# A change to a kernel

A Trainium2 kernel in Tile. Each change is traced through the code before it is run; then its result is given, and at the end why.

## The inputs

From the reference program:

~~~python
D_MODEL = 1024
BATCH = 1
SEQ = 1024
DEPTH = 2
N_MIXERS = 2
D_TOK = 3 * D_MODEL // 4
D_MEM = D_MODEL - D_TOK
HG_EXPAND = 128
HG_HEADS = D_TOK // HG_EXPAND
HG_VDIM = D_TOK // HG_HEADS
HG_CHUNK = 64
GM_CHUNK = 128
GM_GROUPS = 6
GM_GDIM = D_TOK // GM_GROUPS
MEM_LEN = 256
MEM_HEADS = 4
MEM_HDIM = D_MEM // MEM_HEADS
D_FF = -(-8 * D_MODEL // (3 * 256)) * 256
N_A = (DEPTH + 1) // 2
N_B = DEPTH // 2
EPS = 1e-6
kernel_name = "hybrid_hgrn2_gmlp_memxattn"
_first_inputs = setup_inputs
_narrow_inputs = setup_inputs
_drawn_inputs = setup_inputs
def setup_inputs(seed: int = 0) -> dict:
    key = jax.random.key(seed)
    ks = jax.random.split(key, 20)
    f32 = jnp.float32
    def nrm(k, shape, s):
        return jax.random.normal(k, shape, f32) * s
    return {
        "x": nrm(ks[0], (BATCH, SEQ, D_MODEL), 1.0),
        "mem": nrm(ks[1], (BATCH, MEM_LEN, D_MODEL), 1.0),
        "mix_norm": 1.0 + nrm(ks[2], (DEPTH, D_MODEL), 0.02),
        "mem_norm": 1.0 + nrm(ks[3], (DEPTH, D_MODEL), 0.02),
        "w_mem_kv": nrm(ks[4], (DEPTH, D_MODEL, 2 * D_MEM), D_MODEL ** -0.5),
        "w_out": nrm(ks[5], (DEPTH, D_TOK + D_MEM, D_MODEL), (D_TOK + D_MEM) ** -0.5),
        "hg_w_in": nrm(ks[6], (N_A, D_MODEL, 4 * D_TOK + D_MEM), D_MODEL ** -0.5),
        "hg_lb": nrm(ks[7], (DEPTH + 1, D_TOK), 0.5),
        "hg_onorm": 1.0 + nrm(ks[8], (N_A, D_TOK), 0.02),
        "gm_w_in": nrm(ks[9], (N_B, D_MODEL, 2 * D_TOK + D_MEM), D_MODEL ** -0.5),
        "gm_ln_g": 1.0 + nrm(ks[10], (N_B, D_TOK), 0.02),
        "gm_ln_b": nrm(ks[11], (N_B, D_TOK), 0.02),
        "gm_ws": nrm(ks[12], (N_B, GM_GROUPS, GM_CHUNK, GM_CHUNK), GM_CHUNK ** -0.5),
        "gm_bs": 1.0 + nrm(ks[13], (N_B, GM_GROUPS, GM_CHUNK), 0.02),
        "ffn_norm": 1.0 + nrm(ks[14], (DEPTH, D_MODEL), 0.02),
        "w_ffn_in": nrm(ks[15], (DEPTH, D_MODEL, 2 * D_FF), D_MODEL ** -0.5),
        "w_ffn_out": nrm(ks[16], (DEPTH, D_FF, D_MODEL), D_FF ** -0.5),
        "final_norm": 1.0 + nrm(ks[17], (D_MODEL,), 0.02),
    }
def setup_inputs(seed=0):
    import zlib
    import numpy as np
    out = dict(_first_inputs(seed))
    spreads = {}
    factors = {'mem_norm': 8.0,
     'hg_onorm': 5.107,
     'gm_ln_g': 8.0,
     'gm_ln_b': 8.0,
     'gm_bs': 6.528,
     'ffn_norm': 2.962,
     'final_norm': 2.87}
    for name, (base, spread) in spreads.items():
        noise = np.random.default_rng([zlib.crc32(name.encode()), seed]).standard_normal(out[name].shape)
        drawn = base * np.exp(spread * noise) if base else spread * noise
        out[name] = __import__('jax').numpy.asarray(drawn.astype(out[name].dtype))
    for name, factor in factors.items():
        out[name] = (out[name] * factor).astype(out[name].dtype)
    return out
def setup_inputs(seed=0):
    out = dict(_narrow_inputs(seed))
    wider = {'gm_ln_g': 8.31, 'gm_ln_b': 8.3, 'gm_bs': 6.9, 'final_norm': 3.23}
    for name, times in wider.items():
        mean = out[name].mean()
        out[name] = (mean + times * (out[name] - mean)).astype(out[name].dtype)
    return out
def setup_inputs(seed=0):
    import zlib
    import numpy as np
    out = dict(_drawn_inputs(seed))
    spreads = {}
    factors = {}
    for name, (base, spread) in spreads.items():
        noise = np.random.default_rng([zlib.crc32(name.encode()), seed]).standard_normal(out[name].shape)
        drawn = base * np.exp(spread * noise) if base else spread * noise
        out[name] = __import__('jax').numpy.asarray(drawn.astype(out[name].dtype))
    for name, factor in factors.items():
        out[name] = (out[name] * factor).astype(out[name].dtype)
    return out
~~~

## The kernel

This version passes the check below. Parts that the changes do not touch are left out, as marked.

~~~python
from contextlib import ExitStack
import numpy as np
import concourse.bass as bass
import concourse.tile as tile
from concourse import mybir
from concourse._compat import with_exitstack
F32 = mybir.dt.float32
F32R = mybir.dt.float32r
U8 = mybir.dt.uint8
AF = mybir.ActivationFunctionType
ALU = mybir.AluOpType
AX = mybir.AxisListType
P = 128
D = 1024
S = 1024
HALF = 512
KB = D // P
D_TOK = 768
D_MEM = 256
HEADS = 6
M = 256
F_BLOCKS = 22
D_FF = F_BLOCKS * P
EPS = 1e-6
LEVELS = 7
MASKED = 5
MAIN_AHEAD = 2
LN_EXP_SET = 6
MEM_TAGS = [
    [[("f", 2)], [("q", 2)]] * 2,
    [[("k", 1)], [("pr", 4), ("pts", 2)], [("n", 14), ("n", 14)], [("pr", 4), ("pts", 2)]],
]
BESIDE = [
    [("head", 1), ("gate", 0)],
    [("head", 2), ("values", 1)],
    [("head", 3), ("gate", 1)],
    [("head", 4), ("values", 2)],
    [("head", 5), ("gate", 2)],
    [("gate", 3), ("gate", 4), ("gate", 5)],
]
ATT_STEPS = {1: 3, 3: 3, 5: 2, 6: 2, 7: 2}
MIX_STEPS = 15
AHEAD_STEP = 9
C_MIX, C_MEMN, C_FFN, C_FIN, C_ON, C_LNG, C_LNB, C_LB = 0, 16, 32, 48, 56, 62, 68, 74
N_COLS = 92
U_KV = [0, 4]
U_V0 = 8
U_HEAD = 14
U_QM = [32, 40]
U_V1 = 34
U_U = 42
U_WO = [48, 56]
U_FI = [64, 130]
U_FO = [108, 174]
N_UNITS = 196
@with_exitstack
def trunk(ctx: ExitStack, tc: tile.TileContext, xT, memT, wu, cols, wT, bs, ident_in, out):
    nc = tc.nc
    const = ctx.enter_context(tc.tile_pool(name="const", bufs=1))
    xp = ctx.enter_context(tc.tile_pool(name="xp", bufs=16))
    hp = ctx.enter_context(tc.tile_pool(name="hp", bufs=32))
    wp = ctx.enter_context(tc.tile_pool(name="wp", bufs=1))
    nrm = ctx.enter_context(tc.tile_pool(name="nrm", bufs=14))
    ps_mm = ctx.enter_context(tc.tile_pool(name="ps_mm", bufs=4, space=bass.MemoryType.PSUM))
    ps_sm = ctx.enter_context(tc.tile_pool(name="ps_sm", bufs=4, space=bass.MemoryType.PSUM))
    dram = ctx.enter_context(tc.tile_pool(name="dram", bufs=1, space=bass.MemoryType.DRAM))
    def mm_ps():
        return ps_mm.tile([P, HALF], F32, name="mm", tag="mm")
    def sm_ps():
        return ps_sm.tile([P, HALF], F32, name="sm", tag="sm")
    cl = const.tile([P, N_COLS], F32, name="cl")
    nc.sync.dma_start(out=cl, in_=cols)
    ones_d = const.tile([P, P], F32, name="ones_d")
    nc.vector.memset(ones_d, 1.0 / D)
    ones_v = const.tile([P, P], F32, name="ones_v")
    nc.vector.memset(ones_v, 1.0 / P)
    eps = const.tile([P, 1], F32, name="eps")
    nc.vector.memset(eps, EPS)
    gn = const.tile([P, C_LNG], F32, name="gn")
    nc.vector.tensor_scalar(gn, cl[:, :C_LNG], -0.5, None, op0=ALU.mult)
    def gain(c):
        return gn[:, c : c + 1]
    order = []
    order += [U_QM[0], U_QM[0] + 1, U_V0, U_V0 + 1]
    order += [U_KV[0] + i for i in range(4)] + [U_KV[1] + i for i in range(4)]
    order += [U_HEAD, U_HEAD + 1]
    for h in range(HEADS):
        for kind, n in BESIDE[h]:
            order += {
                "head": [U_HEAD + 3 * n, U_HEAD + 3 * n + 1],
                "gate": [U_HEAD + 3 * n + 2],
                "values": [U_V0 + 2 * n, U_V0 + 2 * n + 1],
            }[kind]
    order += [U_WO[0] + i for i in range(8)]
    order += [None]
    order += [U_V1 + i for i in range(6)] + [U_QM[1], U_QM[1] + 1] + [U_U + i for i in range(6)]
    order += [U_WO[1] + i for i in range(8)]
    order += [None]
    ready = {}
    state = {"n": 0, "fetched": 0}
    raws, elsewhere = {}, {}
    def fetch_unit():
        u = order[state["fetched"]]
        state["fetched"] += 1
        raws[u] = raw_tile()
        nc.sync.dma_start(out=raws[u], in_=wu[u])
    def load_unit():
        u = order[state["n"]]
        state["n"] += 1
        if u not in raws:
            fetch_unit()
        raw = raws.pop(u)
        halves = [raw[:, i * HALF : (i + 1) * HALF] for i in range(2)]
        ready[u] = [elsewhere[u](x) if u in elsewhere else wsplit(x) for x in halves]
    def raw_tile():
        return wp.tile([P, 1024], F32, name="raw", tag="raw", bufs=3)
    def wsplit(src):
        hi = wp.tile([P, HALF], F32R, name="wh", tag="wh", bufs=9)
        nc.scalar.copy(hi, src)
        lo = wp.tile([P, HALF], F32R, name="wl", tag="wl", bufs=9)
        nc.vector.tensor_tensor(lo, src, hi.bitcast(F32), op=ALU.subtract)
        return hi, lo
    def wcut(w, at, n=P):
        return cut(w[at // HALF], slice(at % HALF, at % HALF + n))
    def unit(u):
        while u not in ready:
            load_unit()
        at = min(order.index(u) + MAIN_AHEAD, len(order) - 1)
        while state["n"] <= at and order[state["n"]] is not None:
            load_unit()
        return ready[u]
    def split(src, pool=hp, tag="h"):
        bufs = {"bufs": 24} if tag == "e" else {}
        hi = pool.tile([P, HALF], F32R, name="hi", tag=tag, **bufs)
        nc.scalar.copy(hi, src)
        lo = pool.tile([P, HALF], F32R, name="lo", tag=tag, **bufs)
        nc.vector.tensor_tensor(lo, src, hi.bitcast(F32), op=ALU.subtract)
        return hi, lo
    def mm3(ps, a, b, first, last):
        (ah, al), (bh, bl) = a, b
        nc.tensor.matmul(ps, ah, bh, start=first, stop=False)
        nc.tensor.matmul(ps, ah, bl, start=False, stop=False)
        nc.tensor.matmul(ps, al, bh, start=False, stop=last)
    def cut(pair, sl):
        return pair[0][:, sl], pair[1][:, sl]
    def fm_unit(u, acts, kbs=range(KB), bank=mm_ps):
        steps = fm_steps(u, acts, kbs, bank)
        ps = next(steps)
        for _ in steps:
            pass
        return ps
    def fm_steps(u, acts, kbs=range(KB), bank=mm_ps):
        w = unit(u)
        ps = bank()
        kbs = list(kbs)
        for i, kb in enumerate(kbs):
            mm3(ps, wcut(w, kb * P), acts[kb], i == 0, i == len(kbs) - 1)
            yield ps
    def ntile(name):
        return nrm.tile([P, HALF], F32, name=name, tag="n")
    def load_log_tables():
        nc.scalar.add_instruction(
            mybir.InstLoadActFuncSet(name=nc.get_next_instruction_name(), act_func_set_id=LN_EXP_SET, ins=[], outs=[])
        )
    class Sum:
        def __init__(self, adder=None, n=HALF, reload=True, pool=nrm, tag="n", bufs=None):
            self.acc, self.tails, self.adder, self.n, self.reload = None, [], adder or nc.gpsimd, n, reload
            self.count = 0
            self.at = (pool, {"tag": tag} if bufs is None else {"tag": tag, "bufs": bufs})
        def add(self, src, last=False):
            if self.acc is None:
                sq = nrm.tile([P, HALF], F32, name="acc", tag="n")[:, : self.n]
            else:
                sq = self.at[0].tile([P, HALF], F32, name="sq", **self.at[1])[:, : self.n]
            square = nc.scalar.activation(sq, src, AF.Square)
            self.square = square if self.reload else None
            if self.acc is None:
                self.acc = sq
            elif last:
                self.tails.append(sq)
            else:
                self.count += 1
                (nc.vector if self.count > 5 else self.adder).tensor_tensor(self.acc, self.acc, sq, op=ALU.add)
        def rstd(self):
            ps = sm_ps()[:, : self.n]
            parts = [self.acc] + self.tails
            for i, x in enumerate(parts):
                nc.tensor.matmul(ps, ones_d, x, start=i == 0, stop=i == len(parts) - 1)
            return rsqrt(ps, self.square, self.n)
        def rstd_t(self):
            nt = self.n // P
            parts = [self.acc] + self.tails
            ps = sm_ps()[:, :nt]
            for t in range(nt):
                for i, x in enumerate(parts):
                    nc.tensor.matmul(
                        ps[:, t : t + 1], x[:, t * P : (t + 1) * P], ones_d[:, 0:1],
                        start=i == 0, stop=i == len(parts) - 1,
                    )
            return rsqrt(ps, None, nt)
        def piece(self, sl):
            r = Sum(nc.vector, sl.stop - sl.start, self.reload)
            r.acc = self.acc[:, sl]
            return r
    def spread(r, nt):
        rb = nrm.tile([P, HALF], F32, name="rb", tag="n")[:, : nt * P]
        nc.vector.tensor_copy(rb.rearrange("p (t f) -> p t f", f=P), r.unsqueeze(2).broadcast_to([P, nt, P]))
        ps = sm_ps()[:, : nt * P]
        for t in range(nt):
            nc.tensor.transpose(ps[:, t * P : (t + 1) * P], rb[:, t * P : (t + 1) * P], ident)
        return ps
    def rsqrt(ps, after, n=HALF):
        r = nrm.tile([P, HALF], F32, name="r", tag="n")[:, :n]
        a = nrm.tile([P, HALF], F32, name="a", tag="n")[:, :n]
        if after is not None:
            with tc.issue_after(after.ins):
                load_log_tables()
        nc.scalar.activation(r, ps, AF.Ln, bias=eps)
        nc.scalar.activation(r, r, AF.Exp, scale=-0.5)
        nc.vector.tensor_scalar(a, ps, EPS, None, op0=ALU.add)
        nc.vector.tensor_tensor(a, a, r, op=ALU.mult)
        nc.vector.tensor_tensor(a, a, r, op=ALU.mult)
        nc.vector.scalar_tensor_tensor(r, a, -3.0, r, op0=ALU.add, op1=ALU.mult)
        return r
    def normed(xt, r, col, kbs=range(KB)):
        return [pair for _, pair in normed_split([xt[kb] for kb in kbs], r, [col + kb for kb in kbs], lambda: ntile("hf"))]
    def normed_split(xs, r, cols, place, **where):
        res, before = [], None
        for x, c in zip(xs, cols):
            hf = place()
            nc.vector.scalar_tensor_tensor(hf, x, gain(c), r, op0=ALU.mult, op1=ALU.mult)
            if before is not None:
                res.append((before, split(before, **where)))
            before = hf
        return res + [(before, split(before, **where))]
    load_log_tables()
    xin = [[], []]
    def load_x(half, kb):
        t = xp.tile([P, HALF], F32, name="xin", tag="x")
        nc.sync.dma_start(out=t, in_=xT[kb, half])
        xin[half].append(t)
    for kb in range(KB):
        load_x(0, kb)
        if kb in (0, 1):
            raws[order[kb]] = raw_tile()
            state["fetched"] += 1
        if kb in (0, 1, 3, 4):
            part = slice(0, HALF) if kb < 2 else slice(HALF, 2 * HALF)
            u = order[kb % 3 if kb < 4 else 1]
            nc.sync.dma_start(out=raws[u][:, part], in_=wu[u][:, part])
    fetch_unit()
    ident = const.tile([P, P], F32, name="ident")
    for kb in range(KB):
        load_x(1, kb)
        if kb == 1:
            nc.sync.dma_start(out=ident, in_=ident_in)
    acts = [None, None]
    sums = [Sum(nc.vector, reload=False), Sum(nc.vector, reload=False)]
    def gained(half):
        acts[half] = []
        for kb in range(KB):
            x = xin[half][kb]
            hi = hp.tile([P, HALF], F32R, name="hi", tag="h")
            nc.scalar.activation(hi, x, AF.Copy, scale=gain(C_MIX + kb))
            lo = hp.tile([P, HALF], F32R, name="lo", tag="h")
            nc.vector.scalar_tensor_tensor(lo, x, gain(C_MIX + kb), hi.bitcast(F32), op0=ALU.mult, op1=ALU.subtract)
            acts[half].append((hi, lo))
            sums[half].add(x)
    def norms_in(half):
        rt = const.tile([P, 4], F32, name=f"rt{half}")
        nc.vector.tensor_copy(rt, sums[half].rstd_t())
        r = ntile("r")
        nc.scalar.copy(r, spread(rt, 4))
        return r, rt
    gained(0)
    def together(*chains):
        chains = list(chains)
        while chains:
            chains = [c for c in chains if next(c, chains) is not chains]
    kTs = [None, None]
    def attention(layer, pool, qm, b, half, into):
        both = [[], []]
        q, k = split(qm, nrm, "n"), kTs[layer]
        yield
        for tp in range(2):
            pss = [sm_ps() for _ in range(2)]
            for i in range(2):
                t = 2 * tp + i
                for n, (qx, kx) in enumerate(((0, 0), (0, 1), (1, 0))):
                    for j in range(2):
                        hd = slice(j * 64, j * 64 + 64)
                        nc.tensor.matmul(
                            pss[j][:, i * M : (i + 1) * M], q[qx][hd, t * P : (t + 1) * P],
                            k[kx][hd, b * M : (b + 1) * M], start=n == 0, stop=n == 2,
                        )
            yield
            for j, ps in enumerate(pss):
                st = pool.tile([P, 8], F32, name="st", tag="st", bufs=4)
                nc.vector.tensor_reduce(st[:, 0:2], ps.rearrange("p (i m) -> p i m", i=2), axis=AX.X, op=ALU.max)
                nc.vector.tensor_scalar(st[:, 2:4], st[:, 0:2], -0.125, None, op0=ALU.mult)
                pr = pool.tile([P, 2, M], F32, name="pr", tag="pr", bufs=4)
                for i in range(2):
                    nc.scalar.activation(
                        pr[:, i, :], ps[:, i * M : (i + 1) * M], AF.Exp, bias=st[:, 2 + i : 3 + i], scale=0.125,
                        accum_out=st[:, 4 + i : 5 + i],
                    )
                nc.vector.reciprocal(st[:, 6:8], st[:, 4:6])
                for i in range(2):
                    nc.vector.tensor_scalar(pr[:, i, :], pr[:, i, :], st[:, 6 + i : 7 + i], None, op0=ALU.mult)
                both[j].append(pr)
                yield
        turned = []
        for mb in range(2):
            for j in range(2):
                pt = sm_ps()
                for t in range(4):
                    nc.tensor.transpose(
                        pt[:, t * P : (t + 1) * P], both[j][t // 2][:, t % 2, mb * P : (mb + 1) * P], ident
                    )
                pts = ntile("pts") if mb else pool.tile([P, HALF], F32, name="pts", tag="pts", bufs=2)
                nc.scalar.copy(pts, pt)
                turned.append(pts)
                yield
        po = sm_ps()
        for mb in range(2):
            for j in range(2):
                nc.tensor.matmul(
                    po[j * 64 : j * 64 + 64, :], vm[layer][:, mb, b * P + j * 64 : b * P + j * 64 + 64], turned[2 * mb + j],
                    start=(mb == 0), stop=(mb == 1),
                )
        yield
        o = xp.tile([P, HALF], F32, name="mo", tag="x")
        nc.scalar.copy(o, po)
        into[half][6 + b] = o
    def out_proj(layer, ex, heads, x_old, k_order):
        hs = [[None] * KB, [None] * KB]
        for half in range(2):
# ... lines 338 to 341 left out
        LAG, EARLY = 5, 3
# ... lines 343 to 350 left out
        EARLY_AT = a_last - 2
        for n, (d, half) in enumerate(seq):
            t = xp.tile([P, HALF], F32, name="xn", tag="x")
# ... lines 354 to 367 left out
        first = normed_split(
            xn[0], ra, [C_FFN + layer * KB + kb for kb in range(KB)],
            lambda: ex.tile([P, HALF], F32, name="hfa", tag="e", bufs=24),
        )
        return xn, first, sums[1], quads
    class Quad:
        def __init__(self, layer, n, early=None):
# ... lines 375 to 379 left out
            if early is not None:
                r2 = [early.tile([P, HALF], F32, name="r2", tag="e", bufs=24) for _ in range(2)]
# ... lines 382 to 388 left out
        def second(self):
            r2 = raw_tile()
            nc.sync.dma_start(out=r2, in_=wu[self.u2])
            self.a["21"], self.a["22"] = r2[:, :HALF], r2[:, HALF:]
        def early_sums(self):
            a = self.a
            self.weights("4")
            nc.vector.tensor_tensor(a["22"], a["21"], a["22"], op=ALU.add)
            nc.vector.tensor_tensor(a["21"], a["11"], a["21"], op=ALU.subtract)
            nc.vector.tensor_tensor(a["11"], a["22"], a["11"], op=ALU.subtract)
            nc.vector.tensor_tensor(a["12"], a["12"], a["11"], op=ALU.subtract)
            a["5"], a["7"], a["6"], a["3"] = a["22"], a["21"], a["11"], a["12"]
        def sums(self):
            a = self.a
            a["7"] = ntile("s3")
            nc.vector.tensor_tensor(a["7"], a["11"], a["21"], op=ALU.subtract)
            nc.vector.tensor_tensor(a["21"], a["21"], a["22"], op=ALU.add)
            nc.vector.tensor_tensor(a["11"], a["21"], a["11"], op=ALU.subtract)
            nc.vector.tensor_tensor(a["12"], a["12"], a["11"], op=ALU.subtract)
            a["5"], a["6"], a["3"] = a["21"], a["11"], a["12"]
        def weights(self, names):
            for name in names:
                src = self.a[{"1": "11", "2": "12", "4": "22"}.get(name, name)]
                self.w[name] = split(src, self.early, "e") if name in self.apart else wsplit(src)
        def product(self, name, ps, acts, start=False):
            for i in range(4):
                (ah, al), (bh, bl) = cut(self.w[name], slice(i * P, (i + 1) * P)), acts[i]
                for k, (a, b) in enumerate(((ah, bh), (ah, bl), (al, bh))):
                    nc.tensor.matmul(
                        ps, a, b, start=start and i == 0 and k == 0, stop=i == 3 and k == 2, skip_group_check=True
                    )
        def head(self, acts):
            self.head1(acts)
            self.head2(acts)
        def head1(self, acts):
            self.b = mm_ps()
            self.product("1", self.b, acts["1"], True)
            self.c11 = ntile("c11")
            nc.scalar.copy(self.c11, self.b)
        def head2(self, acts, bank=mm_ps):
            a = bank()
            self.product("2", a, acts["2"], True)
            nc.vector.tensor_tensor(self.c11, a, self.c11, op=ALU.add)
        def step(self, name, acts, early=False):
            if name == "3":
                if early:
# ... lines 435 to 463 left out
    def ffn_in(layer, ex, xn, first, rest, quads, hd):
        col = C_FFN + layer * KB
        t = {"1": [first[i][1] for i in range(4)], "2": [first[4 + i][1] for i in range(4)]}
        def normed_b(kb):
            hf = ntile("hfb")
            nc.vector.scalar_tensor_tensor(hf, xn[1][kb], gain(col + kb), r, op0=ALU.mult, op1=ALU.mult)
            return hf
        def ready_b(name):
# ... lines 472 to 488 left out
            else:
# ... lines 490 to 494 left out
                t["4"] = [split(x, ex, "e") for x in t["4"]]
        def finish(n, q, gate):
            f = n // 2 * 2
            if gate is None:
                q.c21 = ntile("c21")
                for src, dst in ((q.b, q.c21), (q.c11, q.c11), (q.u, q.u), (q.p, q.p)):
                    nc.scalar.activation(dst, src, AF.Silu)
                return
            places = ((q.b, gate.c21, f + 1, 0), (q.c11, gate.c11, f, 0), (q.u, gate.u, f, 1), (q.p, gate.p, f + 1, 1))
            for src, g, block, half in places:
                nc.vector.tensor_tensor(g, src, g, op=ALU.mult)
                nc.sync.dma_start(out=hd[block, half], in_=g)
# ... lines 507 to 514 left out
        for _ in range(2):
# ... lines 516 to 532 left out
        gate = early[2]
# ... lines 534 to 544 left out
    def ffn_out(layer, ex, xn, hd, done):
        FH = F_BLOCKS // 2
        LOADS, OPS, CUT = 6, 2, 4
# ... lines 548 to 550 left out
        raw, w, h = {}, {}, {}
        sub = lambda o, a, b: nc.vector.tensor_tensor(o, a, b, op=ALU.subtract)
        def hidden(f, half, pool):
            x = pool.tile([P, HALF], F32, name="hid", **({"tag": "h"} if pool is hp else {"tag": "e", "bufs": 24}))
            nc.sync.dma_start(out=x, in_=hd[f, half])
            return x
        def rows(units, cols):
            x = raw_tile().rearrange("p (u c) -> p u c", c=HALF)
            for i, u in enumerate(units):
                nc.sync.dma_start(out=x[:, i], in_=wu[u0 + u][:, cols])
            return [x[:, i] for i in range(len(units))]
        def in_pairs(p, f, cols):
            if f % 2 == 0:
                fs = range(f, min(f + 2, FH))
                for i, r in zip(fs, rows([FH + i for i in fs], cols)):
                    raw[p, i] = r
        def load(p, f):
            if p == "1":
                s[f] = hp.tile([P, HALF], F32, name="s", tag="h")
# ... lines 570 to 611 left out
        block = {"1": (0, 1), "5": (1, 0), "6": (0, 0), "3": (0, 0), "7": (1, 0), "2": (0, 1), "4": (1, 1)}
        def product(p, f, d, start, sl=slice(0, HALF)):
            (ah, al), (bh, bl) = cut(w[p, f], slice(d * P, (d + 1) * P)), cut(h[p, f], sl)
            for k, (a, b) in enumerate(((ah, bh), (ah, bl), (al, bh))):
                nc.tensor.matmul(
                    banks[d][:, sl], a, b, start=start and f == 0 and k == 0, stop=f == FH - 1 and k == 2,
                    skip_group_check=True,
                )
        def add(p, d, total, sl=slice(0, HALF), last=False):
            db, half = block[p]
            x = xn[half][4 * db + d][:, sl]
            nc.vector.tensor_tensor(x, banks[d][:, sl], x, op=ALU.add)
            if total is not None:
                total.add(x, last)
# ... lines 626 to 629 left out
        for n, (p, f) in enumerate(steps):
# ... lines 631 to 645 left out
            if layer == 1 and p == "4" and f >= CUT:
                if f == FH - 1:
                    for _ in chain:
                        pass
                    for sl in (slice(0, 256), slice(256, HALF)):
# ... lines 651 to 655 left out
                        for _ in done(1, spread(total.rstd_t(), 2) if sl.start else total.rstd(), sl):
                            pass
                continue
            for d in range(4):
                product(p, f, d, start)
            if f == FH - 1:
                for d in range(4):
                    add(p, d, sums[block[p][1]] if p in "3724" else None)
                if p == "2":
                    chain = done(0, sums[0].rstd(), slice(0, HALF))
            if p == "4" and f > 1:
                next(chain, None)
        def second_half():
            for _ in done(1, sums[1].rstd(), slice(0, HALF)):
                pass
        return second_half
    lb = const.tile([P, HEADS], F32, name="lb")
    oml = const.tile([P, HEADS], F32, name="oml")
    lt = const.tile([P, 24], F32, name="lt")
    l3 = cl[:, C_LB : C_LB + 18].rearrange("p (r h) -> p r h", r=3)
    nc.vector.tensor_tensor(lt[:, :6], l3[:, 0], l3[:, 1], op=ALU.max)
    nc.vector.tensor_tensor(lt[:, :6], lt[:, :6], l3[:, 2], op=ALU.max)
    le = lt[:, 6:24].rearrange("p (r h) -> p r h", r=3)
    for i in range(3):
        nc.vector.tensor_tensor(le[:, i], l3[:, i], lt[:, :6], op=ALU.subtract)
    nc.scalar.activation(lt[:, 6:24], lt[:, 6:24], AF.Exp)
    nc.vector.tensor_tensor(lt[:, :6], le[:, 0], le[:, 1], op=ALU.add)
# ... lines 683 to 687 left out
    with tc.tile_pool(name="m0", bufs=1) as mp:
        vt = {}
        def v_steps(pair, halves=(0, 1)):
            ws = [unit(U_V0 + 2 * pair), unit(U_V0 + 2 * pair + 1)]
            for half in halves:
                tiles = [xp.tile([P, HALF], F32, name="v", tag="x") for _ in range(2)]
                for t in range(4):
                    ps = mm_ps()
                    for kb in range(KB):
                        mm3(
                            ps[:, :256], cut(acts[half][kb], slice(t * P, (t + 1) * P)),
                            wcut(ws[kb // 4], (kb % 4) * 256, 256), kb == 0, kb == KB - 1,
                        )
                        if kb < KB - 1:
                            yield 1
                    for j in range(2):
                        nc.scalar.activation(
                            tiles[j][:, t * P : (t + 1) * P], ps[:, j * P : (j + 1) * P], AF.Copy,
                            scale=scales[half][1][:, t : t + 1],
                        )
                    yield 1
                for j in range(2):
                    vt[2 * pair + j, half] = tiles[j]
        def v_pair(pair, halves):
            for _ in v_steps(pair, halves):
                pass
        def memory(layer):
            mh = []
            for i in range(4):
                pair = []
                where = MEM_TAGS[layer][i]
                for tag, bufs in where:
                    n = 2 * HALF // len(where)
                    t = (nrm if tag == "n" else mp).tile([P, n], F32R, name="mh", tag=tag, bufs=bufs)
                    pair += [t[:, j : j + HALF] for j in range(0, n, HALF)]
                for j in range(2):
                    sl, g = slice(j * M, (j + 1) * M), gain(C_MEMN + layer * KB + 2 * i + j)
                    nc.scalar.activation(pair[0][:, sl], mt[i][:, sl], AF.Copy, scale=g)
                    nc.vector.scalar_tensor_tensor(
                        pair[1][:, sl], mt[i][:, sl], g, pair[0][:, sl].bitcast(F32), op0=ALU.mult, op1=ALU.subtract
                    )
                mh.append(pair)
            return mh
        qm = {}
        scales = [None, None]
        for half in range(2):
            pss = [fm_unit(U_QM[0] + b, acts[half], bank=sm_ps) for b in range(2)]
            if half == 0:
                scales[0] = norms_in(0)
            r = scales[half][0]
            for b in range(2):
                t = xp.tile([P, HALF], F32, name="qm", tag="x")
                nc.vector.tensor_tensor(t, pss[b], r, op=ALU.mult)
                qm[b, half] = t
            if half == 0:
                gained(1)
                scales[1] = norms_in(1)
                mt = []
                msum = Sum(nc.vector, reload=False, pool=mp, tag="pr", bufs=4)
                for i in range(4):
                    t = xp.tile([P, HALF], F32, name="memt", tag="x")
                    nc.sync.dma_start(out=t, in_=memT[i])
                    mt.append(t)
                    msum.add(t)
            v_pair(0, [half])
        mhs = [memory(0), None]
        mps = sm_ps()[:, :2]
        for t in range(2):
            for u in range(2):
                nc.tensor.matmul(
                    mps[:, t : t + 1], msum.acc[:, u * M + t * P : u * M + (t + 1) * P], ones_d[:, 0:1],
                    start=u == 0, stop=u == 1,
                )
        mrt = const.tile([P, 2], F32, name="mrt")
        nc.vector.tensor_copy(mrt, rsqrt(mps, None, 2))
        mr = ntile("mr")[:, :M]
        nc.scalar.copy(mr, spread(mrt, 2))
        kT, vm = [], []
        kvs = dram.tile([2, P, 2, M], F32, name="kvs")
        for layer in range(2):
            mh = mhs[layer]
            if layer == 0:
                mhs[1] = memory(1)
            def macts(kb, c0, n):
                return cut(mh[kb // 2], slice((kb % 2) * M + c0, (kb % 2) * M + c0 + n))
            kt, v = (mp.tile([P, 2, M], F32, name=n, **({} if layer == 0 else {"tag": "pr", "bufs": 4})) for n in ("kt", "vm"))
            for b in range(2):
                w = unit(U_KV[layer] + b)
                ps = mm_ps()
                for kb in range(KB):
                    mm3(ps[:, :M], wcut(w, kb * P), macts(kb, 0, M), kb == 0, kb == KB - 1)
                nc.vector.tensor_tensor(kt[:, b, :], ps[:, :M], mr, op=ALU.mult)
            ws = [unit(U_KV[layer] + 2), unit(U_KV[layer] + 3)]
            for b in range(2):
                ps = mm_ps()
                for kb in range(KB):
                    mm3(
                        ps[:, :M], macts(kb, b * P, P), wcut(ws[kb // 4], (kb % 4) * M, M),
                        kb == 0, kb == KB - 1,
                    )
                nc.vector.tensor_scalar(v[:, b, :], ps[:, :M], mrt[:, b : b + 1], None, op0=ALU.mult)
            kT.append(kt)
            vm.append(v)
            if layer == 1:
                nc.sync.dma_start(out=kvs[0], in_=kt)
                nc.sync.dma_start(out=kvs[1], in_=v)
        mk = mp.tile([P, MASKED, 8, 32], U8, name="mk")
        for l in range(MASKED):
# ... lines 796 to 804 left out
            for u in range(2):
                rows = slice(64 * u, 64 * u + 64)
                nc.gpsimd.tensor_copy(
                    mk[rows, l], t[rows, 32 * u : 32 * u + 32].unsqueeze(1).broadcast_to([64, 8, 32])
                )
        id64 = mp.tile([P, 64], F32, name="id64")
        nc.vector.tensor_tensor(id64, ident[:, :64], ident[:, 64:], op=ALU.add)
        sc = mp.tile([P, 8, P], F32, name="sc")
# ... lines 813 to 815 left out
        def head_steps(h):
            f = mp.tile([P, S], F32, name="f", tag="f", bufs=2)
            q = mp.tile([P, S], F32, name="q", tag="q", bufs=2)
# ... lines 819 to 835 left out
        def gate_steps(h):
            for half in range(2):
                for i, ps in enumerate(fm_steps(U_HEAD + 3 * h + 2, acts[half])):
                    if i < KB - 1:
                        yield 2
                g = ntile("g")
                nc.vector.tensor_tensor(g, ps, scales[half][0], op=ALU.mult)
                nc.scalar.activation(g, g, AF.Silu)
                gates[h, half] = g
                gated(h, half)
                yield 2
        def gated(h, half):
            if (h, half) in gates and heads[half][h] is not None:
                o = heads[half][h]
                nc.vector.tensor_tensor(o, o, gates.pop((h, half)), op=ALU.mult)
        NC = S // P
        def head_mix(h):
            f, q = pre[h]
            k = mp.tile([P, S], F32, name="k", tag="k", bufs=1)
            nc.vector.tensor_scalar(k, f, -1.0, 1.0, op0=ALU.mult, op1=ALU.add)
            scd = mp.tile([P, NC, 64], F32, name="scd", tag="scd", bufs=1)
            def halves(ps, m, w):
                view = ps[:, : NC * w].rearrange("p (c t) -> p c t", c=NC)
                for c in range(NC):
                    for at in (0, 64):
                        yield view[at : at + m, c, :], k[:, c * P + at : c * P + at + m], slice(c * P + at, c * P + at + 64)
# ... lines 862 to 871 left out
            def scaled(l, tot):
                n = 1 << l
                nb = S // (2 * n)
                pair = tot[:, : 2 * nb].rearrange("p (b u) -> p b u", u=2)
                for dst, u in ((k, 0), (qd, 1)):
                    view = dst.rearrange("p (b u n) -> p b u n", u=2, n=n)[:, :, u, :]
                    nc.vector.tensor_tensor(
                        view, view, pair[:, :, 1 - u : 2 - u].broadcast_to([P, nb, n]), op=ALU.mult
                    )
            tot = f
            for l in range(LEVELS):
# ... lines 883 to 919 left out
                if l in (0, LEVELS - 1):
                    new = mp.tile([P, nb], F32, name=f"tot{l}", tag=f"tot{l}", bufs=1 if l == 0 else 2)
# ... lines 922 to 936 left out
            def updates(half):
# ... lines 938 to 943 left out
                for c in range(4):
                    cs, n = slice(c * P, (c + 1) * P), 4 * half + c
                    before.append(s)
                    new = mp.tile([P, P], F32, name="s", tag="s", bufs=5)
# ... lines 948 to 952 left out
            def outputs(half):
                v, po = vt[h, half], sm_ps()
                for c in range(4):
                    cs, n = slice(c * P, (c + 1) * P), 4 * half + c
                    if before[n] is not None:
                        nc.tensor.matmul(po[:, cs], before[n], qd[:, n * P : (n + 1) * P], start=True, stop=False)
                    nc.tensor.matmul(po[:, cs], v[:, cs], sc[:, n], start=before[n] is None, stop=True)
                sq = nrm.tile([P, HALF], F32, name="sq", tag="n")
                pos[half] = po, sq, nc.scalar.activation(sq, po, AF.Square)
            def normed_out(half):
                po, sq, square = pos[half]
                pm = sm_ps()
                nc.tensor.matmul(pm, ones_v, sq, start=True, stop=True)
                r = rsqrt(pm, square)
                o = vt[h, half]
                nc.vector.scalar_tensor_tensor(o, po, gain(C_ON + h), r, op0=ALU.mult, op1=ALU.mult)
                heads[half][h] = o
                gated(h, half)
# ... lines 971 to 980 left out
        def all_beside(h):
            for kind, n in BESIDE[h]:
                yield from {"head": head_steps, "gate": gate_steps, "values": v_steps}[kind](n)
        for _ in head_steps(0):
            pass
        costs = {"head": 2 * 4 * KB, "gate": 2 * 2 * KB, "values": 8 * KB}
        with tc.manual_schedule(engines={mybir.EngineType.PE}):
# ... lines 988 to 1008 left out
    xs = dram.tile([KB, 2, P, HALF], F32, name="xs")
    hd = [dram.tile([F_BLOCKS, 2, P, HALF], F32, name=f"hd{i}") for i in range(2)]
    with tc.tile_pool(name="e0", bufs=1) as ex:
# ... lines 1012 to 1014 left out
        def to_layer1(half, r, sl):
            for d in range(KB):
                nc.sync.dma_start(out=xs[d, half], in_=xn[half][d])
            nxt[half] = []
            for kb in range(KB):
                nxt[half] += normed(xn[half], r, C_MIX + KB, [kb])
                yield
        second_half = ffn_out(0, ex, xn, hd[0], to_layer1)
    acts = nxt
    heads = [[None] * KB, [None] * KB]
    with tc.tile_pool(name="m1", bufs=1) as mp:
        for k, part in enumerate((kT, vm)):
            part[1] = mp.tile([P, 2, M], F32, name=f"kv{k}")
            nc.sync.dma_start(out=part[1], in_=kvs[k])
        kTs[1] = split(kT[1].rearrange("p b m -> p (b m)"), nrm, "n")
        vz = [[mp.tile([P, D_TOK], F32, name="vz", tag="vz", bufs=8) for _ in range(4)] for _ in range(2)]
        bn = nrm.tile([P, HALF], F32, name="bn", tag="n")[:, :144].rearrange("p (t c s) -> p t c s", c=3, s=6)
        def v_part(ps, half, t, kb, w, at, n):
            mm3(ps[:, :n], cut(acts[half][kb], slice(t * P, (t + 1) * P)), wcut(w, at, n), kb == 0, kb == KB - 1)
        def v_out(ps, half, t, c, n):
            dst = vz[half][t][:, c * 256 : c * 256 + n]
            nc.scalar.activation(dst, ps[:, :n], AF.Gelu)
            for i in range(n // 256):
                nc.vector.bn_stats(bn[:, half * 4 + t, c + i, :], dst[:, i * 256 : (i + 1) * 256])
# ... lines 1039 to 1055 left out
        for half in range(2):
# ... lines 1057 to 1061 left out
        wt = mp.tile([P, HEADS, P], F32, name="wt")
        nc.sync.dma_start(out=wt, in_=wT)
        tri = nrm.tile([P, HALF], F32, name="tri", tag="n")[:, :P]
# ... lines 1065 to 1069 left out
        bg = mp.tile([P, HEADS, P], F32, name="bg")
        nc.sync.dma_start(out=bg.rearrange("p g t -> p (g t)"), in_=bs.partition_broadcast(P))
        lb128 = mp.tile([P, HEADS], F32, name="lb128")
# ... lines 1073 to 1082 left out
        for b in range(2):
            for half in range(2):
                ps = fm_unit(U_QM[1] + b, acts[half])
                t = xp.tile([P, HALF], F32, name="qm", tag="x")
                nc.scalar.copy(t, ps)
                qm[b, half] = t
        mv = mp.tile([P, 8, 2], F32, name="mv")
        for t in range(8):
            nc.vector.bn_aggr(mv[:, t, :], bn[:, t].rearrange("p c s -> p (c s)"))
        va = mp.tile([P, 8], F32, name="va")
        vr = mp.tile([P, 8], F32, name="vr")
        nc.vector.tensor_scalar(va, mv[:, :, 1], EPS, None, op0=ALU.add)
        nc.scalar.activation(vr, va, AF.Ln)
        nc.scalar.activation(vr, vr, AF.Exp, scale=-0.5)
# ... lines 1097 to 1101 left out
        for half in range(2):
# ... lines 1103 to 1107 left out
            for g in range(HEADS):
# ... lines 1109 to 1114 left out
                o = xp.tile([P, HALF], F32, name="sv", tag="x")
                nc.vector.scalar_tensor_tensor(
                    o.rearrange("p (n t) -> p n t", n=4), ps.rearrange("p (n t) -> p n t", n=4),
                    cl[:, C_LNG + g : C_LNG + g + 1], bg[:, g, :].unsqueeze(1).broadcast_to([P, 4, P]),
                    op0=ALU.mult, op1=ALU.add,
                )
                sv[half][g] = o
        def u_unit(g, half):
            ps = fm_unit(U_U + g, acts[half])
            u = nrm.tile([P, HALF], F32, name="sq", tag="n")
            nc.scalar.activation(u, ps, AF.Gelu)
            nc.vector.tensor_tensor(sv[half][g], sv[half][g], u, op=ALU.mult)
            heads[half][g] = sv[half][g]
        atts = [attention(1, mp, qm[g // 2, g % 2], g // 2, g % 2, heads) for g in range(4)]
        units = [(g, half) for g in range(HEADS) for half in range(2)]
        next(atts[0])
        with tc.manual_schedule(engines={mybir.EngineType.PE}):
            for g in range(4):
                for _ in range(6):
                    next(atts[g])
                if g < 3:
                    next(atts[g + 1])
                u_unit(*units[3 * g])
                u_unit(*units[3 * g + 1])
                for _ in range(4):
                    next(atts[g])
                u_unit(*units[3 * g + 2])
                for _ in atts[g]:
                    pass
    with tc.tile_pool(name="e1", bufs=1) as ex:
        xn, first, rest, quads = out_proj(1, ex, heads, xs, [6, 7, 0, 1, 2, 3, 4, 5])
        ffn_in(1, ex, xn, first, rest, quads, hd[1])
        def final(half, r, sl):
            for d in range(KB):
                o = xn[half][d][:, sl]
                if half == 0:
                    nc.scalar.activation(o, o, AF.Copy, scale=gain(C_FIN + d))
                    nc.gpsimd.tensor_tensor(o, o, r, op=ALU.mult)
                else:
                    nc.vector.scalar_tensor_tensor(o, o, gain(C_FIN + d), r, op0=ALU.mult, op1=ALU.mult)
                (nc.scalar if half and sl.start and d % 2 else nc.sync).dma_start(out=out[d, half, :, sl], in_=o)
                yield
        ffn_out(1, ex, xn, hd[1], final)
def _cols_unit(w, c0):
    return w[:, c0 : c0 + P].reshape(KB, P, P).transpose(1, 0, 2).reshape(P, 1024)
def _moving_units(w, c0):
    a = w[:, c0 : c0 + 256].reshape(2, 4, P, 256).transpose(0, 2, 1, 3)
    return [a[0].reshape(P, 1024), a[1].reshape(P, 1024)]
def _wide_units(w, c0):
    a = w[:, c0 : c0 + HALF].reshape(4, 2, P, HALF).transpose(0, 2, 1, 3)
    return [x.reshape(P, 1024) for x in a]
def _pack(v):
    f = {k: np.asarray(a) for k, a in v.items()}
    units = []
    for i in range(2):
        w = f["w_mem_kv"][i]
        units += [_cols_unit(w, 0), _cols_unit(w, P)] + _moving_units(w, D_MEM)
    w = f["hg_w_in"][0]
    for p in range(3):
        units += _moving_units(w, 2 * D_TOK + 256 * p)
    for h in range(HEADS):
        for part in (1, 0, 3):
            units.append(_cols_unit(w, part * D_TOK + h * P))
    units += [_cols_unit(w, 4 * D_TOK), _cols_unit(w, 4 * D_TOK + P)]
    w = f["gm_w_in"][0]
    units += _wide_units(w, D_TOK) + _moving_units(w, D_TOK + HALF)
    units += [_cols_unit(w, 2 * D_TOK), _cols_unit(w, 2 * D_TOK + P)]
    units += [_cols_unit(w, g * P) for g in range(HEADS)]
    for i in range(2):
        units += [_cols_unit(f["w_out"][i], d * P) for d in range(KB)]
    for i in range(2):
        w = f["w_ffn_in"][i]
        for j in range(F_BLOCKS):
            units += [_cols_unit(w, j * P), _cols_unit(w, D_FF + j * P)]
        units += [f["w_ffn_out"][i][j * P : (j + 1) * P] for j in range(F_BLOCKS)]
    assert len(units) == N_UNITS
    def col(a):
        return a.reshape(-1, P).T
    cols = np.concatenate(
        [col(f[n]) for n in ("mix_norm", "mem_norm", "ffn_norm", "final_norm", "hg_onorm", "gm_ln_g", "gm_ln_b", "hg_lb")],
        axis=1,
    )
    return {
        "xT": f["x"][0].T.reshape(KB, P, 2, HALF).transpose(0, 2, 1, 3),
        "memT": f["mem"][0].T.reshape(4, 2, P, M).transpose(0, 2, 1, 3).reshape(4, P, HALF),
        "wu": np.stack(units),
        "cols": cols,
        "wT": f["gm_ws"][0].transpose(2, 0, 1),
        "bs": f["gm_bs"].reshape(-1),
        "ident": np.eye(P, dtype=np.float32),
    }
def kernel(**inputs):
    import concourse.bacc as _bacc
    from concourse.bass_utils import run_bass_kernel_spmd as _run
    nc = _bacc.Bacc("TRN2", target_bir_lowering=False, num_devices=1, dynamic_dma_scratch_size=1024)
    arrays, args = {}, []
    for name, a in _pack(inputs).items():
        a = np.ascontiguousarray(a)
        arrays[f"in_{name}_dram"] = a
        args.append(nc.dram_tensor(f"in_{name}_dram", a.shape, mybir.dt.from_np(a.dtype), kind="ExternalInput").ap())
    args.append(nc.dram_tensor("out_0_dram", (KB, 2, P, HALF), F32, kind="ExternalOutput").ap())
    with tile.TileContext(nc) as tc:
        trunk(tc, *args)
    r = _run(nc, [arrays], core_ids=[0])
# ... lines 1219 to 1221 left out
~~~

## The check

Each version is built for the chip and then run in the instruction-level simulator with its race detector on. The run must end, and the outputs must be finite and agree with the reference within bounds. A version can fail by a data race, a semaphore race, a deadlock, NaN or inf, wrong values, a read of memory that it has not written, or a refusal by the build. The simulator fills memory that was never written with NaN and refuses most reads of bytes that still belong to an earlier tile. Tile gives a tile its slot at its first write; tiles of one tag take their slots in the order in which the code first writes them, while other ready work may be reordered; a deadlock over slots is found when the kernel is built.

## Change 1, to the kernel above

~~~diff
--- before.py
+++ after.py
@@ -32,15 +32,16 @@
 ]
 BESIDE = [
     [("head", 1), ("gate", 0)],
-    [("head", 2), ("values", 1)],
-    [("head", 3), ("gate", 1)],
+    [("head", 2), ("gate", 1)],
+    [("head", 3), ("gate", 2)],
     [("head", 4), ("values", 2)],
-    [("head", 5), ("gate", 2)],
-    [("gate", 3), ("gate", 4), ("gate", 5)],
+    [("head", 5), ("gate", 3)],
+    [("gate", 4), ("gate", 5)],
 ]
 ATT_STEPS = {1: 3, 3: 3, 5: 2, 6: 2, 7: 2}
 MIX_STEPS = 15
 AHEAD_STEP = 9
+WARM = 14
 C_MIX, C_MEMN, C_FFN, C_FIN, C_ON, C_LNG, C_LNB, C_LB = 0, 16, 32, 48, 56, 62, 68, 74
 N_COLS = 92
 U_KV = [0, 4]
@@ -69,7 +70,7 @@
     def sm_ps():
         return ps_sm.tile([P, HALF], F32, name="sm", tag="sm")
     cl = const.tile([P, N_COLS], F32, name="cl")
-    nc.sync.dma_start(out=cl, in_=cols)
+    nc.scalar.dma_start(out=cl, in_=cols)
     ones_d = const.tile([P, P], F32, name="ones_d")
     nc.vector.memset(ones_d, 1.0 / D)
     ones_v = const.tile([P, P], F32, name="ones_v")
@@ -81,7 +82,7 @@
     def gain(c):
         return gn[:, c : c + 1]
     order = []
-    order += [U_QM[0], U_QM[0] + 1, U_V0, U_V0 + 1]
+    order += [U_QM[0], U_QM[0] + 1] + [U_V0 + i for i in range(4)]
     order += [U_KV[0] + i for i in range(4)] + [U_KV[1] + i for i in range(4)]
     order += [U_HEAD, U_HEAD + 1]
     for h in range(HEADS):
@@ -239,15 +240,17 @@
         t = xp.tile([P, HALF], F32, name="xin", tag="x")
         nc.sync.dma_start(out=t, in_=xT[kb, half])
         xin[half].append(t)
+    def half_unit(i, j):
+        u = order[i]
+        if u not in raws:
+            raws[u] = raw_tile()
+            state["fetched"] += 1
+        part = slice(j * HALF, (j + 1) * HALF)
+        nc.sync.dma_start(out=raws[u][:, part], in_=wu[u][:, part])
     for kb in range(KB):
         load_x(0, kb)
-        if kb in (0, 1):
-            raws[order[kb]] = raw_tile()
-            state["fetched"] += 1
-        if kb in (0, 1, 3, 4):
-            part = slice(0, HALF) if kb < 2 else slice(HALF, 2 * HALF)
-            u = order[kb % 3 if kb < 4 else 1]
-            nc.sync.dma_start(out=raws[u][:, part], in_=wu[u][:, part])
+        if kb in (0, 2, 3, 4):
+            half_unit(*((0, 0), None, (1, 0), (0, 1), (1, 1))[kb])
     fetch_unit()
     ident = const.tile([P, P], F32, name="ident")
     for kb in range(KB):
@@ -256,22 +259,26 @@
             nc.sync.dma_start(out=ident, in_=ident_in)
     acts = [None, None]
     sums = [Sum(nc.vector, reload=False), Sum(nc.vector, reload=False)]
-    def gained(half):
-        acts[half] = []
-        for kb in range(KB):
+    def gained(half, kbs=range(KB)):
+        acts[half] = acts[half] or []
+        for kb in kbs:
             x = xin[half][kb]
             hi = hp.tile([P, HALF], F32R, name="hi", tag="h")
             nc.scalar.activation(hi, x, AF.Copy, scale=gain(C_MIX + kb))
             lo = hp.tile([P, HALF], F32R, name="lo", tag="h")
             nc.vector.scalar_tensor_tensor(lo, x, gain(C_MIX + kb), hi.bitcast(F32), op0=ALU.mult, op1=ALU.subtract)
             acts[half].append((hi, lo))
+    def squared(half):
+        for x in xin[half]:
             sums[half].add(x)
-    def norms_in(half):
+    def roots_in(half):
         rt = const.tile([P, 4], F32, name=f"rt{half}")
         nc.vector.tensor_copy(rt, sums[half].rstd_t())
+        return rt
+    def spread_in(rt):
         r = ntile("r")
         nc.scalar.copy(r, spread(rt, 4))
-        return r, rt
+        return r
     gained(0)
     def together(*chains):
         chains = list(chains)
@@ -708,9 +715,6 @@
                     yield 1
                 for j in range(2):
                     vt[2 * pair + j, half] = tiles[j]
-        def v_pair(pair, halves):
-            for _ in v_steps(pair, halves):
-                pass
         def memory(layer):
             mh = []
             for i in range(4):
@@ -730,26 +734,84 @@
             return mh
         qm = {}
         scales = [None, None]
-        for half in range(2):
-            pss = [fm_unit(U_QM[0] + b, acts[half], bank=sm_ps) for b in range(2)]
-            if half == 0:
-                scales[0] = norms_in(0)
-            r = scales[half][0]
+        spare = iter(["f", "f", "q", "q"])
+        def split_qm(src):
+            t = mp.tile([P, S], F32R, name="mh", tag=next(spare), bufs=2)
+            nc.scalar.copy(t[:, :HALF], src)
+            nc.vector.tensor_tensor(t[:, HALF:], src, t[:, :HALF].bitcast(F32), op=ALU.subtract)
+            return t[:, :HALF], t[:, HALF:]
+        for b in range(2):
+            elsewhere[U_QM[0] + b] = split_qm
+        def v_products(pss, half, i):
+            w = unit(U_V0 + i)
+            for t in range(4):
+                for kb in (2 * i, 2 * i + 1):
+                    mm3(
+                        pss[t], cut(acts[half][kb], slice(t * P, (t + 1) * P)), wcut(w, (kb % 2) * HALF, HALF),
+                        kb == 0, kb == KB - 1,
+                    )
+        def v_out(pss, half):
+            tiles = [xp.tile([P, HALF], F32, name="v", tag="x") for _ in range(4)]
+            for t in range(4):
+                for j in range(4):
+                    nc.scalar.activation(
+                        tiles[j][:, t * P : (t + 1) * P], pss[t][:, j * P : (j + 1) * P], AF.Copy,
+                        scale=scales[half][1][:, t : t + 1],
+                    )
+            for j in range(4):
+                vt[j, half] = tiles[j]
+        def queries(half, b, kbs, pss):
+            w = unit(U_QM[0] + b)
+            for kb in kbs:
+                mm3(pss[b], wcut(w, kb * P), acts[half][kb], kb == 0, kb == KB - 1)
+        def queries_out(half, pss):
             for b in range(2):
                 t = xp.tile([P, HALF], F32, name="qm", tag="x")
-                nc.vector.tensor_tensor(t, pss[b], r, op=ALU.mult)
+                nc.vector.tensor_tensor(t, pss[b], scales[half][0], op=ALU.mult)
                 qm[b, half] = t
-            if half == 0:
-                gained(1)
-                scales[1] = norms_in(1)
-                mt = []
-                msum = Sum(nc.vector, reload=False, pool=mp, tag="pr", bufs=4)
-                for i in range(4):
-                    t = xp.tile([P, HALF], F32, name="memt", tag="x")
-                    nc.sync.dma_start(out=t, in_=memT[i])
-                    mt.append(t)
-                    msum.add(t)
-            v_pair(0, [half])
+        with tc.manual_schedule(engines={mybir.EngineType.PE}):
+            idle = mm_ps()
+            for _ in range(WARM):
+                nc.tensor.matmul(idle[:, :P], ones_d, ones_d, start=True, stop=True)
+            pss = [sm_ps(), sm_ps()]
+            for b in range(2):
+                queries(0, b, range(4), pss)
+            for kb in range(4, KB):
+                for b in range(2):
+                    queries(0, b, [kb], pss)
+            squared(0)
+            vps = [mm_ps() for _ in range(4)]
+            for i in range(2):
+                v_products(vps, 0, i)
+            gained(1, range(5))
+            rt = roots_in(0)
+            for i in range(2, 3):
+                v_products(vps, 0, i)
+            scales[0] = spread_in(rt), rt
+            v_products(vps, 0, 3)
+            queries_out(0, pss)
+            gained(1, range(5, KB))
+            v_out(vps, 0)
+            pss = [sm_ps() for _ in range(2)]
+            for kb in range(KB):
+                for b in range(2):
+                    queries(1, b, [kb], pss)
+            squared(1)
+            mt = []
+            msum = Sum(nc.vector, reload=False, pool=mp, tag="pr", bufs=4)
+            for i in range(4):
+                t = xp.tile([P, HALF], F32, name="memt", tag="x")
+                nc.sync.dma_start(out=t, in_=memT[i])
+                mt.append(t)
+                msum.add(t)
+            vps = [mm_ps() for _ in range(4)]
+            rt = roots_in(1)
+            v_products(vps, 1, 0)
+            scales[1] = spread_in(rt), rt
+            queries_out(1, pss)
+            for i in range(1, 4):
+                v_products(vps, 1, i)
+            v_out(vps, 1)
         mhs = [memory(0), None]
         mps = sm_ps()[:, :2]
         for t in range(2):
@@ -1170,8 +1232,7 @@
         w = f["w_mem_kv"][i]
         units += [_cols_unit(w, 0), _cols_unit(w, P)] + _moving_units(w, D_MEM)
     w = f["hg_w_in"][0]
-    for p in range(3):
-        units += _moving_units(w, 2 * D_TOK + 256 * p)
+    units += _wide_units(w, 2 * D_TOK) + _moving_units(w, 2 * D_TOK + HALF)
     for h in range(HEADS):
         for part in (1, 0, 3):
             units.append(_cols_unit(w, part * D_TOK + h * P))
~~~

### Trace

1. Hunks in order.
 - `BESIDE`: gates 1 to 5 move, `("values", 1)` goes. Tags n, x, mm.
 - `WARM = 14`.
 - `cl` load moves to the scalar queue.
 - `order`: indices 2 to 5 become U_V0..U_V0+3.
 - `half_unit`: half loads of raw tiles (tag raw, 3 slots).
 - `gained` takes `kbs`. `squared` is split off from `gained`, and `roots_in` and `spread_in` replace `norms_in` (tags h, n, sm; const rt0, rt1).
 - `v_pair` removed.
 - New opening: `split_qm` on tags f and q, `v_products`, `v_out`, `queries`, and a PE manual block on mm and sm banks.
 - `_pack`: V units become four wide plus two moving.

2. `BESIDE` against `order`. Heads 1 to 5 each appear once. Gates 0,1,2,3,4,5 appear once. Values 2 appears once, giving U_V0+4 and U_V0+5. Values 0 and 1 are the four units placed in front. `all_beside` walks the same list, so each unit is requested in `order`'s sequence. The loop that paces these steps is left out. `costs` is keyed by kind and no kind changed.

3. The raw fetches. kb 0 gives `half_unit(0,0)`, fetched=1. kb 2 gives (1,0), fetched=2. kb 3 gives (0,1) and kb 4 gives (1,1), so both halves of both tiles are written. The `None` at index 1 is never selected. `fetch_unit()` then takes order[2], fetched=3. The first `load_unit` not in `raws` has n=3 and fetches order[3], which agrees.

4. `cl` from ACT: a plain DMA is allowed there, and `gn` and the later readers name the same tile, so Tile orders them.

5. Does `spare` run out? `load_unit` calls the function once per half, two units, so four calls: f, f, q, q. Exactly four entries, each loaded once. A tile is [128,1024] F32R, 4096 bytes, the size of `f` and `q`. Halves [0:512] and [512:1024] are written by scalar and vector, and `wcut(w, kb*P)` reads w[kb//4]. `memory(0)` takes f,q,f,q after the manual block. Its writes wait for the last `queries(1, ...)`, which needs nothing from `memory`. No cycle.

6. The wh/wl slots, 9 each. The QM units no longer take any. V0..V3 take 8. `unit(U_V0+3)` has index 5 and prefetches to 7, so KV0 and KV1 ask for 4 more, 12 in all. KV0's first half takes slot 9. Its second half waits for V0, whose last reader is `v_products(vps, 1, 0)`. Does that read need anything behind the waiting copy? It needs acts[1] (tag h), mm banks and V0 itself, which is split already, so no further slot of wh, wl or raw. The raws of KV0 and KV1 stay occupied meanwhile, but no unit past index 7 is requested before the block ends. Each V unit frees as PE passes i=0..3, so the chain drains.

7. hp tag h: acts[0] is 16 tiles, acts[1] another 16, total 32 of 32. `gained(1, range(5))` plus `range(5, KB)` gives kb 0 to 7 in order. The second-half queries read all eight only after both calls.

8. PSUM, mm (4 banks). `idle` takes one and has no reader. Its 14 products are fp32 [128,128] from the memset `ones_d`, 128 columns. vps of half 0 needs four, the last one following `idle` on PE. vps of half 1 waits for `v_out(vps, 0)`, which needs rt0 and x slots. rt0 comes from `roots_in(0)`, earlier in PE order than the third and fourth v units. No wait points forward.

9. PSUM, sm (4 banks). Queries 2, roots 1, spread 1 make 4. The half-1 pair can take the roots and spread banks once rsqrt and the scalar copy have read them. Roots and spread of half 1 take those freed by `queries_out(0)`. That reads `scales[0][0]`, already assigned. Closed.

10. Accumulation flags. Query banks: start at kb 0, stop at kb 7, one bank per b. V banks: unit i covers kb 2i and 2i+1 for t=0..3, start at i=0's first product, stop at i=3's last. Several groups are open at once, but each in its own bank. The Trainium skill's PSUM page says a first-matmul clear covers only the bank it writes, so no partial sum is lost. In `rstd_t` four one-column groups share a bank, each complete before the next start, and the clear leaves data intact.

11. x slots, 16. The xin tiles fill all 16. `queries_out(0)` takes 2 and `v_out` 4; these need xin[0] released, whose last readers are in `squared(0)`, written earlier. The four memt tiles use the last 2 of xin[0] and 2 of xin[1], after `squared(1)`. Half 1's qm (2) and v (4) take the other 6 of xin[1]. Live then: qm 4, v 8, memt 4 = 16, exactly full. Does anything want a 17th while memt lives? The readers of memt are msum and both `memory` calls, and `memory(1)` runs at the top of the layer loop; neither allocates x. In the printed lines the next are values 2, four tiles: 12 v + 4 qm = 16, memt gone. `attention` splits qm before allocating `mo`, one for one. `head_steps` is partly left out.

12. n slots, 14. Opening: two scales, Sum accumulators, squares, r/a/rb, well below 14 held. In the head loop a gate for h now precedes `normed_out(h)` for h=1,2,4, so 2 gate tiles are held. Held with them at most, counted on the printed lines: scales 2, attention q 2, pts 2, sq 2, r and a 2, together 12. `rsqrt` for the other half reuses the freed pair. This fits, as far as printed lines show.

13. Layout of V. `_wide_units` reshapes to (4,2,P,512), so unit i holds kb=2i and 2i+1 at columns 0 and 512. `wcut(w, (kb % 2) * HALF, HALF)` picks w[0] or w[1], full width. Output column j*128 is head j, stored at tokens t in `vt[j, half]`. The last two moving units cover columns 512 to 767, and `v_steps(2)` reads `ws[kb // 4]`, `(kb % 4) * 256`, filling vt[4] and vt[5]. Unit count stays 6, N_UNITS holds.

14. Scaling and names. V is scaled by `scales[half][1][:, t]`, q by the spread row, both as before. `rt` is passed as an argument. `v_out` is redefined in m1 only after these calls. `v_pair` has no printed caller left; some lines of the head loop are left out.

15. Operands. Vector instructions in `split_qm` and `queries_out` take at most one PSUM input. ACT evacuates V to SBUF; gpsimd touches only SBUF squares. `ident` is loaded before `spread_in` reads it.

16. No fault was found. The riskiest new access is the prefetch of KV units into wh while V0..V3 are still wanted by half 1; `v_products(vps, 1, 0)` needs none of the waiting slots and releases V0. Next is the exactly full x tag, closed by `squared(0)` and `squared(1)` preceding the tiles that need their slots. Residual doubt lies in slot pressure inside left-out head-loop lines. The forecast is a pass.

Verdict before the run: it passes the check (chance of passing: 84 in 100).

### Result

The version passed the check.

## Why change 1 passed

A near version deadlocked:

~~~text
DeadlockException: Deadlock detected!
Tile wh_314 (needed by I-315, InstTensorCopy from kernel.py::120) is waiting for a slot of tag 'wh' (without tag= or offset=, a tile's tag is its name) of pool 'wp' (bufs=9); all of that tag's slots are held by wh_199, wh_203, wh_207, wh_211, wh_215, wh_219, wh_237, wh_241, wh_310.
Tile raw_454 (needed by I-455, InstDMACopy from kernel.py::107) is waiting for a slot of tag 'raw' (without tag= or offset=, a tile's tag is its name) of pool 'wp' (bufs=3); all of that tag's slots are held by raw_308, raw_342, raw_411.
If the tiles on a line above must be live at the same time, raise bufs= for their tag or give some of them another tag.
[cut]
~~~

From that version to this one:

~~~diff
--- before.py
+++ after.py
@@ -735,4 +735,12 @@
         qm = {}
         scales = [None, None]
+        spare = iter(["f", "f", "q", "q"])
+        def split_qm(src):
+            t = mp.tile([P, S], F32R, name="mh", tag=next(spare), bufs=2)
+            nc.scalar.copy(t[:, :HALF], src)
+            nc.vector.tensor_tensor(t[:, HALF:], src, t[:, :HALF].bitcast(F32), op=ALU.subtract)
+            return t[:, :HALF], t[:, HALF:]
+        for b in range(2):
+            elsewhere[U_QM[0] + b] = split_qm
         def v_products(pss, half, i):
             w = unit(U_V0 + i)
~~~

The tightest place is tag `wh`, nine slots, because both halves share the QM weights and U_V0 to U_V0+3. The deciding rule comes from code and message: a slot is freed only after its tile's last access, here a read, and the manual block fixes that reader's place on PE.

The near version lacks `elsewhere[U_QM[0] + b] = split_qm`, so both QM units go through `wsplit`. Loads run two units ahead: QM 4 halves, U_V0 2, U_V0+1 2 and the first half of U_V0+2 make nine. The message shows nine `wh` holders and `wh_314` waiting, likely the second half of U_V0+2. QM is read again by `queries(1, b, [kb], pss)`, which stands on PE after `v_products(vps, 0, i)` for i=2, and that call needs the missing half. That closes the cycle.

Here the QM splits use `f`, `f`, `q`, `q`: two unit loads, four calls, four tiles, two slots per tag. The four V units take eight `wh`, and the first half of U_KV[0] the ninth. Its second half waits for U_V0, whose last read, `v_products(vps, 1, 0)`, needs none of the waiting slots. `memory(0)` takes `f` and `q` again only once the half-1 queries have read them.

On a chip. No chip run of this version is shown, and a pass in the simulator leaves that open.

The trace in hindsight. The forecast was right. Steps 5 and 6 decided it: four splits outside `wh`, then eight V slots plus one. Three statements are false. Step 1: "gates 1 to 5 move"; in `BESIDE` only gates 1, 2 and 3 change entry, while 4 and 5 stay in entry 5. Step 12: "for h=1,2,4"; gate 4 stands in entry 5, and the entries holding their own head's gate are 0, 1, 2 and 5. Step 15: "gpsimd touches only SBUF squares"; the opening's sums are built with `nc.vector` as their adder, so gpsimd adds no squares there, and elsewhere it also copies the masks `mk` and multiplies in `final`. None of its printed operands is in PSUM, so the conclusion stands. Step 12's slot total and step 2's pacing rested on left-out lines; the pass settles, at the build, that those slots suffice.

To carry over. When a manual PE order lets weights serve two halves of the input, count the split slots held until the second half's read, including the units loaded ahead. Check that no instruction placed before that read on PE needs a half that takes one slot more.
